# A change to a kernel

A Trainium2 kernel in raw Bass. Each change is traced through the code before it is run; then its result is given, and at the end why.

## The inputs

From the reference program:

~~~python
D_MODEL = 1024
BATCH = 1
SEQ = 512
DEPTH = 1
CHUNK = 64
Q_BLOCK = 128
EPS = 1e-6
H_A = 4
DH_A = 64
W_A = H_A * 2 * DH_A
H_B = 8
DH_B = 64
W_B = H_B * DH_B
H_I = 4
D_I = 64
TOPK_MAX = 256
N_MEM = 256
H_X = 4
DH_X = D_MODEL // H_X
N_GROUPS = 4
EXP_PER_GROUP = 8
N_EXPERTS = N_GROUPS * EXP_PER_GROUP
TOP_K_INNER = 2
D_EXPERT = 512
MOE_BLOCK = 256
IN_WIDTHS = (H_A * 2 * DH_A, H_A * 2 * DH_A, H_A * 2 * DH_A, H_B * DH_B, DH_B, DH_B, H_I * D_I, D_I, H_I)
D_IN = sum(IN_WIDTHS)
IN_SPLITS = tuple(sum(IN_WIDTHS[:i + 1]) for i in range(len(IN_WIDTHS) - 1))
kernel_name = "hybrid_diff_dsa_hiermoe_block"
_drawn_inputs = setup_inputs
def setup_inputs(seed: int = 0) -> dict:
    key = jax.random.key(seed)
    ks = jax.random.split(key, 32)
    def nrm(k, shape, scale):
        return jax.random.normal(k, shape, jnp.float32) * scale
    def gain(k, shape):
        return 1.0 + 0.02 * jax.random.normal(k, shape, jnp.float32)
    L, D = DEPTH, D_MODEL
    return {
        "x": nrm(ks[0], (BATCH, SEQ, D), 1.0),
        "mem": nrm(ks[1], (BATCH, N_MEM, D), 1.0),
        "mix_norm": gain(ks[2], (L, D)),
        "w_in": nrm(ks[3], (L, D, D_IN), D ** -0.5),
        "lam_q1": nrm(ks[4], (L, DH_A), 0.1),
        "lam_k1": nrm(ks[5], (L, DH_A), 0.1),
        "lam_q2": nrm(ks[6], (L, DH_A), 0.1),
        "lam_k2": nrm(ks[7], (L, DH_A), 0.1),
        "diff_subln": gain(ks[8], (L, 2 * DH_A)),
        "w_branch_a": nrm(ks[9], (L, W_A, D), W_A ** -0.5),
        "w_branch_b": nrm(ks[10], (L, W_B, D), W_B ** -0.5),
        "w_gate": nrm(ks[11], (L, D, 2 * D), D ** -0.5),
        "b_gate": nrm(ks[12], (L, 2 * D), 0.02),
        "w_out": nrm(ks[13], (L, D, D), D ** -0.5),
        "cross_norm": gain(ks[14], (L, D)),
        "mem_norm": gain(ks[15], (L, D)),
        "w_cq": nrm(ks[16], (L, D, D), D ** -0.5),
        "w_ckv": nrm(ks[17], (L, D, 2 * D), D ** -0.5),
        "w_co": nrm(ks[18], (L, D, D), D ** -0.5),
        "ffn_norm": gain(ks[19], (L, D)),
        "w_group": nrm(ks[20], (L, D, N_GROUPS), D ** -0.5),
        "b_group": nrm(ks[21], (L, N_GROUPS), 0.01),
        "w_router": nrm(ks[22], (L, D, N_EXPERTS), D ** -0.5),
        "b_router": nrm(ks[23], (L, N_EXPERTS), 0.01),
        "w1": nrm(ks[24], (L, N_EXPERTS, D, D_EXPERT), D ** -0.5),
        "w3": nrm(ks[25], (L, N_EXPERTS, D, D_EXPERT), D ** -0.5),
        "w2": nrm(ks[26], (L, N_EXPERTS, D_EXPERT, D), D_EXPERT ** -0.5),
        "final_norm": gain(ks[27], (D,)),
    }
def setup_inputs(seed=0):
    import zlib
    import numpy as np
    out = dict(_drawn_inputs(seed))
    spreads = {}
    factors = {'lam_q2': 2.759,
     'b_gate': 4.429,
     'cross_norm': 6.169,
     'mem_norm': 8.0,
     'b_group': 56.736,
     'b_router': 33.808,
     'final_norm': 9.706,
     'ffn_norm': 8.0}
    for name, (base, spread) in spreads.items():
        noise = np.random.default_rng([zlib.crc32(name.encode()), seed]).standard_normal(out[name].shape)
        drawn = base * np.exp(spread * noise) if base else spread * noise
        out[name] = __import__('jax').numpy.asarray(drawn.astype(out[name].dtype))
    for name, factor in factors.items():
        out[name] = (out[name] * factor).astype(out[name].dtype)
    return out
~~~

## The kernel

This version passes the check below. Parts that the changes do not touch are left out, as marked.

~~~python
import math
import concourse.bass as bass
from concourse import mybir
EPS = 1e-6
D = 1024
SEQ = 512
P = 128
KT = D // P
TT = SEQ // P
CHUNK = 64
H_A, DH_A = 4, 64
H_B, DH_B = 8, 64
# ... lines 13 to 17 left out
DH_X = D // H_X
# ... lines 19 to 35 left out
def build(nc, x, mem, mix_norm, w_in, lam_q1, lam_k1, lam_q2, lam_k2, diff_subln, w_branch_a, w_branch_b,
# ... lines 37 to 45 left out
    def at(name, shape, dtype, start, offset=0):
        return nc.alloc_sbuf_tensor_at(name, shape, dtype, offset=start + offset)
    KB = 1024
    R_RAW = region(48 * KB)
# ... lines 50 to 52 left out
    R_C = region(41 * KB)
    R_H = region(16 * KB)
# ... lines 55 to 77 left out
    vbwi = at("vbwi", [DH_B + H_I, SEQ], f32, R_B)
    qaT = at("qaT", [P, H_A, SEQ], f32, R_C)
    kaT = at("kaT", [P, H_A, SEQ], f32, R_C, 8 * KB)
    va = at("va", [P, TT, 512], f32, R_C, 16 * KB)
    qbT = at("qbT", [P, 4, SEQ], f32, R_C, 24 * KB)
    kbT = at("kbT", [P, SEQ], f32, R_C, 32 * KB)
    kiT = at("kiT", [P, SEQ], f32, R_C, 34 * KB)
    qiT = at("qiT", [P, 2, SEQ], f32, R_C, 36 * KB)
    vb = at("vb", [P, TT, DH_B], f32, R_C, 40 * KB)
# ... lines 87 to 93 stand in the diff
    mT_lo = at("mT_lo", [P, KT, N_MEM], f32r, R_C, 24 * KB)
    vc = at("vc", [P, MT, D], f32, R_C, 32 * KB)
    oT_hi = at("oT_hi", [P, KT, SEQ], f32r, R_C, 16 * KB)
    fT = at("fT", [P, KT, SEQ], f32, R_C, 16 * KB)
    gain_f = at("gain_f", [P, D], f32, R_C)
    gain_o = at("gain_o", [P, D], f32, R_C, 4 * KB)
    RT = 1988
    rt = at("rt", [P, RT], f32, R_C, 8 * KB)
    wr = at("wr", [P, KT, NG + NE], f32, R_C, 32 * KB)
    tri = at("tri", [P, P], bf16, R_C, 40 * KB)
    ones = at("ones", [P, P], bf16, R_C, 40 * KB + 256)
# ... lines 105 to 111 stand in the diff
    sg = at("sg", [P, DE], f32, R_C, 20 * KB)
    Hs = at("Hs", [P, DE], f32, R_C, 22 * KB)
    HT = at("HT", [P, 4, P], f32, R_C, 28 * KB)
    gg = at("gg", [P, DE], f32, R_C, 30 * KB)
    Yh = at("Yh", [P, D], f32r, R_C)
    Yl = at("Yl", [P, D], f32r, R_C, 32 * KB)
    S = at("S", [P, SEQ], f32r, R_C, 39 * KB)
# ... lines 119 to 146 left out
    sbuf = [[at(f"s{a}{m}", [P, SEQ], f32, R_RAW, (32, 36, 24)[a] * KB + 2 * KB * m) for m in (0, 1)]
            for a in range(3)]
    pT = [[at(f"pT{a}{m}", [P, TT, P], f32, R_RAW, (40, 28)[a] * KB + 2 * KB * m) for m in (0, 1)]
# ... lines 150 to 163 left out
    ident = small("ident", [P, P])
    cols = small("cols", [P, 49])
# ... lines 166 to 174 left out
    ssum = small("ssum", [P, 3, 4])
    rsum = small("rsum", [P, 3, 4])
# ... lines 177 to 245 left out
    CH_G = [fm_chunk(wg, 256 * j) for j in range(8)]
# ... lines 247 to 266 left out
    A_UNITS = [("A", qt, hd) for qt in range(TT) for hd in range(H_A)]
    B_UNITS = [("B", qt, pair) for qt in range(TT) for pair in range(H_B // 2)]
    UNITS = A_UNITS + B_UNITS
    steps = [("norm", "x"), ("cols",), ("split", 0)]
    steps += [("xT", k) for k in range(KT)] + [("split", 1), ("lambda",)]
    def fm(n, js=(0, 1)):
# ... lines 273 to 276 left out
    def tm(n, kind, between=()):
# ... lines 278 to 293 left out
    for n in CH_QA + CH_KA:
        for j in (0, 1):
# ... lines 296 to 298 left out
            if j == 1:
                steps.append(("split", n + 2))
            select(4)
    steps.append(("tm", CH_VA, "va", 0))
    select(5)
    steps += [("split", CH_VA + 2), ("score", 0), ("score", 1), ("tm", CH_VA, "va", 1)]
    select(5)
    steps += [("tmout", CH_VA, "va"), ("split", CH_VA + 3)]
    steps += [("exp", 0), ("exp", 1), ("score", 2)]
    for n in CH_QB:
        steps.append(("fm", n, 0))
        select(3)
        if n == CH_QB[1]:
            steps.append(("fin", 0))
        steps.append(("fm", n, 1))
        steps.append(("split", n + 2))
        select(3)
    YA_NORM = len(A_UNITS) + 2
    gate_tiles = [(CH_G[g // 2], g % 2) for g in range(2 * KT)]
    for u in range(len(UNITS)):
        steps.append(("tr", u))
        if u + 1 < len(UNITS):
            steps.append(("fin", u + 1))
        if u + 3 < len(UNITS):
            _, qt, _ = UNITS[u + 3]
            assert not any(q <= qt for _, q, _ in selecting) or UNITS[u + 3][0] == "A"
            steps.append(("score", u + 3))
        if u + 2 < len(UNITS):
            steps.append(("exp", u + 2))
        if u % 4 == 0 and u:
            steps.append(("split", CH_G[u // 4 - 1] + 2))
        if u < 2 * len(gate_tiles):
            n, j = gate_tiles[u // 2]
            steps.append(("fm" if u % 2 else "fm_half", n, j))
        steps.append(("av", u))
        select(1)
        if u == YA_NORM:
# ... lines 336 to 342 stand in the diff
        steps.append(("split", n + 2))
    steps.append(("norm", "mem"))
    tm(CH_WO[0], "wo0")
    n = CH_WO[1]
    steps += [("tm", n, "wo1", 0), ("split", n + 2)] + [("mT", k) for k in range(KT // 2)]
    steps += [("tm", n, "wo1", 1), ("tmout", n, "wo1")] + [("mT", k) for k in range(KT // 2, KT)]
    steps += [("split", n + 3), ("norm", "h1")]
    for n in CH_CK:
        fm(n)
    tm(CH_CV[0], "vc0")
    n = CH_CV[1]
    steps += [("tm", n, "vc1", 0), ("split", n + 2)] + [("cT", k) for k in range(KT // 2)]
    steps += [("tm", n, "vc1", 1), ("tmout", n, "vc1")] + [("cT", k) for k in range(KT // 2, KT)]
    steps.append(("split", n + 3))
    fm(CH_CQ[0])
    for hx in range(1, H_X):
        n = CH_CQ[hx]
        steps.append(("fm", n, 0))
# ... lines 361 to 364 left out
        steps += [("cfin", hx - 1), ("fm", n, 1), ("ctr", hx - 1), ("split", n + 2), ("cscore", hx)]
    steps += [("cav", H_X - 2), ("cfin", H_X - 1)]
    n = CH_CO[0]
    steps += [("tm", n, "co0", 0), ("ctr", H_X - 1), ("tm_last", n, "co0"), ("split", n + 2), ("cav", H_X - 1),
              ("tm", n, "co0", 1), ("tmout", n, "co0"), ("split", n + 3)]
# ... lines 370 to 372 left out
    steps = [s for s in steps if s[0] != "split" or s[1] < NCH]
    steps += [("norm", "h2"), ("rank",), ("x_at",)]
    use, fills = {}, [0]
    def fill(*key):
        use[key] = (fills[0] % 8, fills[0] // 8)
        fills[0] += 1
    for s in steps:
        kind = s[0]
        if kind == "fm_half":
            fill("fm", *s[1:])
        elif s in use:
            continue
        elif kind in ("cols", "xT", "mT", "cT", "fm", "vbwi", "vbwiT", "index", "yT", "rank", "x_at", "av"):
# ... lines 386 to 394 left out
        elif kind in ("score", "tr"):
            u = UNITS[s[1]]
            for m in range(1 if (kind, u[0]) == ("tr", "A") else 2):
                fill(kind, s[1], m)
        elif kind in ("merge", "cscore", "ctr", "cav"):
            for m in (0, 1):
                fill(*s, m)
    bank_uses = [max([n + 1 for b, n in use.values() if b == bank] or [0]) for bank in range(8)]
    sem = nc.alloc_semaphore
    bank_full = [sem(f"bank_full{b}") for b in range(8)]
    bank_free = [sem(f"bank_free{b}") for b in range(8)]
    raw_loaded = [sem(f"raw_loaded{s}") for s in range(RING)]
    e_loaded = [sem(f"e_loaded{s}") for s in range(NS)]
    w_hi, w_lo, half_used = sem("w_hi"), sem("w_lo"), sem("half_used")
    in_loaded, mem_loaded, h_loaded, gain_loaded = (sem(n) for n in ("in_loaded", "mem_loaded", "h_loaded", "gain_loaded"))
    x_loaded = [sem(f"x_loaded{t}") for t in range(TT)]
    const_done, keys_copied = sem("const_done"), sem("keys_copied")
    lam_sum, lam_exp = sem("lam_sum"), sem("lam_exp")
    router_scaled = sem("router_scaled")
    n_sum, n_mean, n_root, n_out = (sem(n) for n in ("norm_sum", "norm_mean", "norm_root", "norm_out"))
# ... lines 415 to 420 stand in the diff
    slots_done = sem("slots_done")
    dve_chain, act_chain, pool_chain = sem("dve_chain"), sem("act_chain"), sem("pool_chain")
    blk_loaded, xt_done, xt_kept, e_wused = sem("blk_loaded"), sem("xt_done"), sem("xt_kept"), sem("e_wused")
    sg_done, gg_done, h_done, turned, ht_kept = sem("sg_done"), sem("gg_done"), sem("h_done"), sem("turned"), sem("ht_kept")
    y_half, yh_kept, yl_kept, s_done = sem("y_half"), sem("yh_kept"), sem("yl_kept"), sem("s_done")
    comb_made, comb_added = sem("comb_made"), sem("comb_added")
    over_loaded, over_pe, over_act, over_dve = (sem(f"over_{n}") for n in ("loaded", "pe", "act", "dve"))
    xf_stored, x_tab, x_found = sem("xf_stored"), sem("x_tab"), sem("x_found")
    diag_made, rows_made, gate_tab, gates_found = sem("diag_made"), sem("rows_made"), sem("gate_tab"), sem("gates_found")
    rows_spread = sem("rows_spread")
    cleared = sem("cleared")
    over_seen, over_clear, over_tab, over_chain = sem("over_seen"), sem("over_clear"), sem("over_tab"), sem("over_chain")
    over_found, over_x, over_link = sem("over_found"), sem("over_x"), sem("over_link")
    over_read = sem("over_read")
    out_done = sem("out_done")
    NORMS, SUM_UPTO, OUT_UPTO, NORM_NO = {}, {}, {}, {}
    roots = [0]
    for name, tiles in (("x", TT), ("ya", 1), ("mem", MT), ("h1", TT), ("h2", TT), ("out", TT)):
        NORM_NO[name] = roots[0] + 1
        roots[0] += {"x": TT // 2, "h2": TT, "out": TT // 2}.get(name, 1)
        NORMS[name] = tiles
        OUT_UPTO[name] = sum(NORMS.values())
# ... lines 443 to 449 stand in the diff
    halves = [s[1] for s in steps if s[0] == "tm" and s[3] == 0]
    def used_when(n):
        if n in halves:
            return half_used, halves.index(n) + 1
        if n - 1 in halves:
# ... lines 455 to 457 left out
        elif n == CH_K:
            key = ("fm", n, 0)
        elif n in CH_BR:
            key = ("merge", n, 1, 1)
        else:
            key = ("fm", n, 1)
        return bank_full[use[key][0]], use[key][1] + 1
# ... lines 465 to 525 left out
    with block:
# ... lines 527 to 598 left out
        def _(pool):
# ... lines 600 to 604 left out
            link(pool.memset(ident[:, :], 0.0))
            link(pool.affine_select(out=ident[:, :], in_=ident[:, :], compare_op=ALU.not_equal, fill=1.0,
# ... lines 607 to 612 left out
                    places = row[:, BLK * half:BLK * half + BLK].rearrange("p (x m u) -> p x m u", m=8, u=4)
                    for odd, up, base in ((0, 1, 0), (1, -1, 15)):
                        pool.iota(places[:, :, :, odd::2], pattern=[[32 * rank, 2], [up * rank, 8], [16 * rank, 2]],
                                  base=base * rank + second * half, channel_multiplier=0, allow_small_or_imprecise_dtypes=True)
            for dst, pattern, base, up in ((pairs, [[2 * BLK, NQ]], 0, 0), (odd_e, [[0, NE // 2], [1, 2]], 0, 0), (p_col, [[0, 1]], 0, 1),
# ... lines 618 to 628 stand in the diff
            link(pool.affine_select(out=tri[:, :], in_=ones[:, :], compare_op=ALU.is_gt, fill=0.0,
                                    base=0, pattern=[[1, P]], channel_multiplier=-1))
            pool.iota(rt[:, 64:64 + NE], pattern=[[1, NE]], base=0, channel_multiplier=0,
                      allow_small_or_imprecise_dtypes=True).then_inc(const_done, 1)
            def take_pair(p):
# ... lines 634 to 661 left out
        def _(act):
            def tile_of(*key):
                b, n = use[key]
                act.wait_ge(bank_full[b], n + 1)
                return ps[b]
            def freed(*key):
                return bank_free[use[key][0]]
            def copied(*key):
                b, n = use[key]
                act.wait_ge(bank_free[b], n + 1)
# ... lines 672 to 700 left out
            for s in steps:
                kind = s[0]
                if kind == "cols":
                    p = tile_of(*s)
                    act.activation(cols[:, 0:40], p[:, 0:40], ACT.Copy)
                    act.activation(cols[:, 41:49], p[:, 41:49], ACT.Copy)
                    act.activation(cols[:, 40:41], p[:, 40:41], ACT.Copy, scale=1.0 - LAMBDA_INIT).then_inc(freed(*s), 1)
# ... lines 708 to 715 left out
                elif kind == "co":
                    t = s[1]
                    if t == 0:
                        act.activation(sqr[:, 15:16], ident[:, 0:1], ACT.Sqrt)
                    act.wait_ge(n_sum, SUM_UPTO["h1"] + t)
                    copied("tm", CH_CO[1], t)
# ... lines 722 to 728 left out
                elif kind == "split":
# ... lines 730 to 734 left out
                    act.activation(whi[n % 2][:, 0:w], raw[n % RING][:, 0:w], ACT.Copy).then_inc(w_hi, 1)
                elif kind in ("xT", "mT", "cT"):
                    k = s[1]
                    ncol = N_MEM if kind == "mT" else SEQ
                    dst, g0 = {"xT": (xT_hi, 0), "mT": (mT_hi, 16), "cT": (cT_hi, 8)}[kind]
                    p = tile_of(*s)
                    if s == ("xT", 0):
                        copied("cols")
# ... lines 743 to 754 stand in the diff
                                   tile_of(*s, 0)[:, :].rearrange("p (k n) -> p k n", n=P), ACT.Copy).then_inc(freed(*s, 0), 1)
                elif kind == "fm":
                    n, j = s[1:]
                    p = tile_of(*s)
                    if n == CH_K:
                        lower, upper = slice(0, 64), slice(64, P)
                        act.activation(kbT[lower, :], p[lower, :], ACT.Copy)
                        act.activation(kiT[upper, :], p[upper, :], ACT.Copy).then_inc(freed(*s), 1)
                        copied(*s)
                        act.dma_start(kiT[lower, :], kiT[upper, :]).then_inc(keys_copied, 16)
                        act.dma_start(kbT[upper, :], kbT[lower, :]).then_inc(keys_copied, 16)
                    elif n == CH_QI:
                        act.activation(qiT[:, j, :], p[:, :], ACT.Copy).then_inc(freed(*s), 1)
                    elif n in CH_QA:
                        act.activation(qaT[:, 2 * CH_QA.index(n) + j, :], p[:, :], ACT.Copy,
                                       scale=DH_A ** -0.5).then_inc(freed(*s), 1)
                    elif n in CH_KA:
                        act.activation(kaT[:, 2 * CH_KA.index(n) + j, :], p[:, :], ACT.Copy).then_inc(freed(*s), 1)
                    elif n in CH_QB:
                        act.activation(qbT[:, 2 * CH_QB.index(n) + j, :], p[:, :], ACT.Copy,
                                       scale=DH_B ** -0.5).then_inc(freed(*s), 1)
                    elif n in CH_G:
                        g = 2 * CH_G.index(n) + j
                        act.activation(gates[:, g, :], p[:, :], ACT.Identity,
                                       bias=cols[:, 24 + g:25 + g]).then_inc(freed(*s), 1)
                    elif n in CH_CK:
                        act.activation(kcT[:, 2 * CH_CK.index(n) + j, :], p[:, 0:N_MEM], ACT.Copy).then_inc(freed(*s), 1)
                    elif n in CH_CQ:
                        act.activation(qcT[:, 2 * CH_CQ.index(n) + j, :], p[:, :], ACT.Copy,
                                       scale=DH_X ** -0.5).then_inc(freed(*s), 1)
                elif kind == "vbwi":
                    act.activation(vbwi[:, :], tile_of(*s)[0:DH_B + H_I, :], ACT.Copy).then_inc(freed(*s), 1)
                elif kind == "vbwiT":
                    p = tile_of(*s)[:, 0:TT * 68].rearrange("p (t n) -> p t n", n=68)
                    act.activation(wi[:, :, :], p[:, :, 64:68], ACT.Copy, scale=H_I ** -0.5 * D_I ** -0.5)
                    act.activation(vb[:, :, :], p[:, :, 0:64], ACT.Copy).then_inc(freed(*s), 1)
                elif kind == "tmout" and s[2] in ("va", "vc0", "vc1"):
                    n, what = s[1:]
                    for t in range(MT if what != "va" else TT):
                        p = tile_of("tm", n, t)
                        dst = va[:, t, :] if what == "va" else vc[:, t, 512 * int(what[2]):512 * int(what[2]) + 512]
                        act.activation(dst, p[:, :], ACT.Copy).then_inc(freed("tm", n, t), 1)
                elif kind == "index":
                    qt, hd = s[1:]
                    q = (qt - 1) * H_I + hd
                    p = tile_of(*s)
                    if q >= 2:
                        act.wait_ge(index_added, q - 1)
                    act.activation(sbuf[1][q % 2][:, 0:kv(qt)], p[:, 0:kv(qt)], ACT.Relu).then_inc(freed(*s), 1)
                elif kind == "exp":
                    u = s[1]
                    _, qt, _ = UNITS[u]
                    for m in (0, 1):
                        act.wait_ge(max_done, 2 * u + m + 1)
# ... lines 809 to 814 stand in the diff
                    for m in range(1 if br == "A" else 2):
                        p = tile_of("tr", u, m)
                        if u >= 2:
                            tile_of("av", u - 2)
                        act.activation(pT[u % 2][m][:, 0:qt + 1, :], p[:, 0:kv(qt)].rearrange("p (s q) -> p s q", q=P),
                                       ACT.Copy).then_inc(freed("tr", u, m), 1)
                elif kind == "av":
                    u = s[1]
                    br, qt, j = UNITS[u]
                    if br == "A":
                        p = tile_of(*s)
                        act.activation(p[:, P:2 * P], p[:, 0:P], ACT.Square, scale=rsum[:, u % 3, 0:1],
# ... lines 827 to 832 stand in the diff
                    for g in (2 * s[1], KT + 2 * s[1]):
                        v = gates[:, g:g + 2, :].rearrange("p g n -> p (g n)")
                        act.activation(v, v, ACT.Sigmoid).then_inc(sig_done, 1)
                elif kind == "merge":
                    i = MERGES.index(s)
                    act.wait_ge(mg_sum, i + 1)
                    act.activation(mg_hi[:, i, :], gates[:, i, :], ACT.Copy).then_inc(mg_high, 1)
                elif kind == "cscore":
                    hx = s[1]
                    for m in (0, 1):
                        act.wait_ge(cmax_done, 2 * hx + m + 1)
                        for a in (0, 1):
                            qt = 2 * m + a
                            e = act.activation(cp[:, hx % 2, qt, :],
                                               ps[use[("cscore", hx, m)][0]][:, N_MEM * a:N_MEM * a + N_MEM],
                                               ACT.Exp, bias=nmax[:, hx % 2, qt:qt + 1],
                                               accum_out=ssum[:, hx % 2, qt:qt + 1])
                        e.then_inc(freed("cscore", hx, m), 1)
                elif kind == "ctr":
                    hx = s[1]
                    for m in range(MT):
                        p = tile_of("ctr", hx, m)
                        if hx >= 1:
                            tile_of("cav", hx - 1, 1)
                        act.activation(cpT[:, m, :], p[:, :], ACT.Copy).then_inc(freed("ctr", hx, m), 1)
                elif kind == "cav":
                    hx = s[1]
                    for m in (0, 1):
                        act.activation(oT_hi[:, 2 * hx + m, :], tile_of("cav", hx, m)[:, :], ACT.Copy).then_inc(act_hi, 1)
# ... lines 862 to 865 left out
            def rows_kept(p):
# ... lines 867 to 869 left out
                act.activation(XT[p % 2][:, 0:4, :], ps[0][:, :].rearrange("p (k n) -> p k n", n=P), ACT.Copy).then_inc(xt_kept, 1)
            def hidden(p):
# ... lines 872 to 874 left out
                act.activation(HT[:, :, :], ps[TURN_BANK[p]][:, :].rearrange("p (f n) -> p f n", n=P), ACT.Copy).then_inc(ht_kept, 1)
            def output(p):
                if p:
                    act.wait_ge(comb_made, NC * p)
                for n in (0, 1):
# ... lines 880 to 883 left out
                    act.activation(Yh[:, 512 * n:512 * n + 512], ps[4 + n][:, :], ACT.Copy).then_inc(yh_kept, 1)
            rows_kept(0)
            for p in range(NPAIR):
# ... lines 887 to 894 left out
                if p == 0:
                    act.wait_ge(slots_done, 1)
                    for k, bank in enumerate((3, 6)):
                        act.wait_ge(rows_made, k + 1)
                        act.activation(slot_row[:, k, :], ps[bank][:, :], ACT.Copy).then_inc(rows_spread, 1)
# ... lines 900 to 906 left out
            with act.If(n_over > 0):
                with act.Fori(NE, n_over + NE) as i:
# ... lines 909 to 915 left out
                    act.activation(Us_o[0:BLK, :], ps[2][0:BLK, :], ACT.Copy).then_inc(over_act, 1)
# ... lines 917 to 932 left out
        def _(dve):
# ... lines 934 to 938 left out
            def tile_of(*key):
                b, n = use[key]
                dve.wait_ge(bank_full[b], n + 1)
                return ps[b]
            def freed(*key):
                return bank_free[use[key][0]]
            def copied(*key):
                b, n = use[key]
                dve.wait_ge(bank_free[b], n + 1)
# ... lines 948 to 975 left out
            def norm_of_tile(name, t):
                dve.wait_ge(n_sum, SUM_UPTO[name] - TT + t + 1)
                inverse_root(name, D, slice(t, t + 1), t)
                dve.scalar_tensor_tensor(h[:, t, :], h[:, t, :], rs[:, t:t + 1], gain_o[:, :],
                                         ALU.mult, ALU.mult).then_inc(n_out, 1)
            for s in steps:
# ... lines 982 to 984 left out
                elif kind == "lambda":
# ... lines 986 to 992 left out
                    link(dve.tensor_tensor(neglam[:, 2:3], neglam[:, 1:2], neglam[:, 0:1], ALU.subtract))
                    link(dve.tensor_scalar(neglam[:, 0:1], neglam[:, 2:3], -LAMBDA_INIT, None, ALU.add))
                elif kind == "split":
# ... lines 996 to 998 left out
                    dve.tensor_tensor(wlo[n % 2][:, 0:w], raw[n % RING][:, 0:w],
                                      whi[n % 2][:, 0:w].bitcast(f32), ALU.subtract).then_inc(w_lo, 1)
                elif kind in ("xT", "mT", "cT"):
                    k = s[1]
                    ncol = N_MEM if kind == "mT" else SEQ
                    lo, hi, g0 = {"xT": (xT_lo, xT_hi, 0), "mT": (mT_lo, mT_hi, 16), "cT": (cT_lo, cT_hi, 8)}[kind]
                    dve.wait_ge(act_hi, T_NO[s])
# ... lines 1006 to 1019 stand in the diff
                    copied(*s)
                    r, w = sbuf[1][q % 2][:, 0:kv(qt)], work[qt][:, :]
                    if hd == 0:
                        dve.tensor_scalar(w, r, wi[:, qt, hd:hd + 1], None, ALU.mult).then_inc(index_added, 1)
                    else:
                        dve.scalar_tensor_tensor(w, r, wi[:, qt, hd:hd + 1], w, ALU.mult, ALU.add).then_inc(index_added, 1)
                    dve.wait_ge(index_added, q + 1)
                    if hd == H_I - 1:
                        link(dve.memset(work[qt][0:CHUNK, kv(qt) - CHUNK:kv(qt)], -BIG))
                elif kind == "topk":
# ... lines 1030 to 1033 left out
                    if r == NROUND - 1:
                        link(dve.tensor_scalar(w, w, TAKEN / 3, BIG, ALU.is_gt, ALU.mult))
                        link(dve.tensor_tensor(w, w, dist[:, SEQ - kv(qt):SEQ], ALU.add))
                elif kind == "score":
                    u = s[1]
                    br, qt, j = UNITS[u]
                    for m in (0, 1):
                        if br == "A" or qt == 0:
                            d = dist[:, SEQ - kv(qt):SEQ]
                        else:
                            d = work[qt][:, :]
                        slope = 2.0 ** (-8.0 * (j + 1) / H_A) if br == "A" else 2.0 ** (-8.0 * (2 * j + m + 1) / H_B)
                        p = tile_of("score", u, m)
                        b = sbuf[u % 3][m][:, 0:kv(qt)]
                        if u >= 3 and m == 0:
                            tile_of("tr", u - 3, 0 if UNITS[u - 3][0] == "A" else 1)
                        dve.scalar_tensor_tensor(b, d, -slope, p[:, 0:kv(qt)], ALU.mult, ALU.add).then_inc(freed("score", u, m), 1)
                        copied("score", u, m)
                        dve.tensor_reduce(nmax[:, u % 3, m:m + 1], b, AX.X, ALU.max, negate=True).then_inc(max_done, 1)
                elif kind == "fin":
                    u = s[1]
                    br, qt, _ = UNITS[u]
                    dve.wait_ge(exp_done, 2 * u + 2)
                    if u >= 3:
                        copied("av", u - 3)
                    if br == "A":
                        link(dve.reciprocal(rsum[:, u % 3, 0:2], ssum[:, u % 3, 0:2]))
                        link(dve.tensor_scalar(rsum[:, u % 3, 2:3], rsum[:, u % 3, 1:2], neglam[:, 0:1],
                                               ssum[:, u % 3, 0:1], ALU.mult, ALU.mult))
# ... lines 1063 to 1078 stand in the diff
                    y = ya[:, :, :].rearrange("p t (j n) -> p (t j) n", n=P)
                    dve.tensor_tensor(y, y, rs[:, 0:16].unsqueeze(2).to_broadcast([P, 16, P]), ALU.mult).then_inc(n_out, 1)
                elif kind == "merge":
                    i = MERGES.index(s)
                    dve.wait_ge(sig_done, 2 * (i // 2) + 2)
                    g0, g1 = gates[:, i, :], gates[:, KT + i, :]
                    dve.tensor_tensor(g0, tile_of(*s, 0)[:, :], g0, ALU.mult).then_inc(freed(*s, 0), 1)
                    dve.tensor_tensor(g1, tile_of(*s, 1)[:, :], g1, ALU.mult).then_inc(freed(*s, 1), 1)
                    copied(*s, 0)
                    copied(*s, 1)
                    dve.tensor_tensor(g0, g0, g1, ALU.add).then_inc(mg_sum, 1)
                    dve.wait_ge(mg_high, i + 1)
                    dve.tensor_tensor(mg_lo[:, i, :], g0, mg_hi[:, i, :].bitcast(f32), ALU.subtract).then_inc(mg_low, 1)
                elif kind == "co":
                    t = s[1]
                    v = h[:, t, 512:1024]
                    dve.tensor_tensor(v, tile_of("tm", CH_CO[1], t)[:, :], v, ALU.add).then_inc(freed("tm", CH_CO[1], t), 1)
                    if t == 0:
                        dve.wait_ge(gain_loaded, 16 * 6)
                        dve.tensor_tensor(wr[:, :, :], wr[:, :, :],
                                          cols[:, 41:49].unsqueeze(2).to_broadcast([P, KT, NG + NE]),
# ... lines 1100 to 1105 left out
                elif kind == "fT":
                    t = s[1]
                    dve.tensor_copy(fT[:, 4:8, P * t:P * t + P],
                                    tile_of(*s, 1)[:, :].rearrange("p (k n) -> p k n", n=P)).then_inc(freed(*s, 1), 1)
                elif kind == "hn":
                    t = s[1]
                    dve.wait_ge(n_sum, SUM_UPTO["h2"] - TT + t + 1)
                    inverse_root("h2", D, slice(t, t + 1), t)
# ... lines 1114 to 1117 left out
                elif kind == "tmout" and s[2][:2] in ("wo", "co"):
                    n, what = s[1:]
                    half = int(what[2])
                    if what == "wo0":
                        dve.wait_ge(h_loaded, 16)
                    for t in range(TT):
                        v = h[:, t, 512 * half:512 * half + 512]
                        dve.tensor_tensor(v, tile_of("tm", n, t)[:, :], v, ALU.add).then_inc(freed("tm", n, t), 1)
# ... lines 1126 to 1138 left out
                elif kind == "cav":
                    hx = s[1]
                    for m in (0, 1):
                        dve.wait_ge(act_hi, len(T_NO) + 2 * hx + m + 1)
                        dve.tensor_tensor(oT_lo[:, 2 * hx + m, :], tile_of("cav", hx, m)[:, :],
                                          oT_hi[:, 2 * hx + m, :].bitcast(f32), ALU.subtract).then_inc(freed("cav", hx, m), 1)
            wide = [P, TT, NG + NE]
            p = tile_of("logits")[:, 0:TT * (NG + NE)].rearrange("p (t n) -> p t n", t=TT)
            dve.tensor_tensor(r_log, p, rs[:, 0:TT].unsqueeze(2).to_broadcast(wide), ALU.mult).then_inc(freed("logits"), 1)
# ... lines 1148 to 1159 left out
            dve.tensor_tensor(r_gdif, gl, r_gmax.unsqueeze(2).to_broadcast([P, TT, NG]), ALU.subtract).then_inc(route_in, 1)
# ... lines 1161 to 1168 left out
            dve.tensor_tensor(r_d2, r_m2, r_m1, ALU.subtract).then_inc(route_in, 1)
# ... lines 1170 to 1196 left out
            dve.tensor_scalar(x_at[:, :], tile_of("x_at")[:, 0:NE // 2], float(NONE_AT), None, ALU.add).then_inc(x_found, 1)
            p = tile_of("rank")[:, 0:(TT + 1) * NE].rearrange("p (t e) -> p t e", e=NE)
            dve.tensor_copy(r_rank, p).then_inc(freed("rank"), 1)
# ... lines 1200 to 1218 left out
            dve.tensor_tensor(diag[:, :, :], ident[:, :].unsqueeze(1).to_broadcast(wide),
                              slot_f[:, :].unsqueeze(2).to_broadcast(wide), ALU.mult).then_inc(diag_made, 1)
# ... lines 1221 to 1246 left out
            def rest(p):
                for n in (0, 1):
                    dve.wait_ge(yh_kept, 2 * p + n + 1)
                    c = slice(512 * n, 512 * n + 512)
                    dve.tensor_tensor(Yl[:, c], ps[4 + n][:, :], Yh[:, c].bitcast(f32), ALU.subtract).then_inc(yl_kept, 1)
# ... lines 1252 to 1351 left out
        def _(pe):
            def opened(*key):
                b, n = use[key]
                if n:
                    pe.wait_ge(bank_free[b], n)
# ... lines 1357 to 1359 left out
            def copied(*key):
                b, n = use[key]
                pe.wait_ge(bank_free[b], n + 1)
# ... lines 1363 to 1375 left out
            for s in steps:
                kind = s[0]
                if kind == "cols":
                    pe.wait_ge(const_done, 1)
                    for t in range(TT):
                        pe.wait_ge(n_out, t + 1)
                        if t == TT - 1:
                            pe.wait_ge(in_loaded, 16 * 10)
                            pe.transpose(opened("cols")[:, 0:49], crows[:, :], ident[0:49, 0:49]).then_inc(full("cols"), 1)
                        for k in range(KT - 1):
                            ins = pe.transpose(opened("xT", k)[:, P * t:P * t + P], xrow[:, t, P * k:P * k + P], ident[:, :])
                            if t == TT - 1:
                                ins.then_inc(full("xT", k), 1)
                elif s[0] == "xT" and s[1] < KT - 1:
                    pass
                elif kind == "fT":
                    t = s[1]
                    copied("tm", CH_CO[1], t)
                    for half in (0, 1):
                        o = opened(*s, half)
                        for k in range(4):
                            kk = 4 * half + k
                            ins = pe.transpose(o[:, P * k:P * k + P], h[:, t, P * kk:P * kk + P], ident[:, :])
                        ins.then_inc(full(*s, half), 1)
                elif kind == "co":
# ... lines 1401 to 1404 left out
                    for k in range(4):
                        a = slice(P * t, P * t + P)
                        ins = product(ps[use["tm", n, t][0]][:, :], oT_hi[:, 4 + k, a], oT_lo[:, 4 + k, a],
                                      bhi[:, k, :], blo[:, k, :], False, k == 3)
                    ins.then_inc(full("tm", n, t), 1)
                elif kind in ("xT", "mT", "cT"):
                    name, src = {"xT": ("x", xrow), "mT": ("mem", mrow), "cT": ("h1", hn)}[kind]
                    k = s[1]
                    if k == 0:
                        pe.wait_ge(n_out, OUT_UPTO[name])
                    o = opened(*s)
                    for t in range(NORMS[name]):
# ... lines 1417 to 1430 stand in the diff
                    halved = ("fm_half", n, j) in steps
                    if n in CH_CK:
                        bhi, blo, ncol, src = mT_hi, mT_lo, N_MEM, "mT"
                    elif n in CH_CQ:
                        bhi, blo, ncol, src = cT_hi, cT_lo, SEQ, "cT"
                    else:
                        bhi, blo, ncol, src = xT_hi, xT_lo, SEQ, "xT"
# ... lines 1438 to 1442 left out
                    o = (ps[use["fm", n, j][0]] if halved and kind == "fm" else opened("fm", n, j))[:, 0:ncol]
                    ahi, alo = wview(n)
                    c = slice(P * j, P * j + P)
                    for k in ks:
                        if j == 0 and n in (CH_K, CH_CK[0], CH_CQ[0]):
                            copied(src, k)
                        ins = product(o, ahi[:, k, c], alo[:, k, c], bhi[:, k, :], blo[:, k, :], k == 0, k == KT - 1)
                    if kind == "fm":
                        ins.then_inc(full(*s), 1)
                elif kind == "vbwi":
# ... lines 1453 to 1455 left out
                    for k in range(KT):
                        ins = product(o[0:DH_B + H_I, :], ahi[:, k, :], alo[:, k, :], xT_hi[:, k, :], xT_lo[:, k, :],
                                      k == 0, k == KT - 1)
                    ins.then_inc(full(*s), 1)
                elif kind == "vbwiT":
                    copied("vbwi")
                    o = opened(*s)
                    for t in range(TT):
                        ins = pe.transpose(o[:, 68 * t:68 * t + 68], vbwi[:, P * t:P * t + P],
                                           ident[0:DH_B + H_I, 0:DH_B + H_I])
# ... lines 1466 to 1506 left out
                elif kind == "index":
                    qt, hd = s[1:]
                    if (qt, hd) == (1, 0):
                        pe.wait_ge(keys_copied, 32)
                        for j in (0, 1):
                            copied("fm", CH_QI, j)
                        copied("vbwiT")
                    a = slice(64 * (hd % 2), 64 * (hd % 2) + 64)
                    pe.matmul(opened(*s)[:, 0:kv(qt)], qiT[a, hd // 2, P * qt:P * qt + P], kiT[a, 0:kv(qt)],
                              start=True, stop=True).then_inc(full(*s), 1)
                elif kind == "score":
                    u = s[1]
                    br, qt, j = UNITS[u]
                    if (qt, j) == (0, 0):
                        for n in CH_QA + CH_KA if br == "A" else CH_QB:
                            for jj in (0, 1):
                                copied("fm", n, jj)
                    for m in (0, 1):
                        a = slice(64 * m, 64 * m + 64)
                        q = (qaT if br == "A" else qbT)[a, j, P * qt:P * qt + P]
                        k = kaT[a, j, 0:kv(qt)] if br == "A" else kbT[a, 0:kv(qt)]
                        pe.matmul(opened("score", u, m)[:, 0:kv(qt)], q, k, start=True, stop=True).then_inc(full("score", u, m), 1)
                elif kind == "tr":
                    u = s[1]
                    br, qt, _ = UNITS[u]
                    pe.wait_ge(fin_done, u + 1)
                    for m in range(1 if br == "A" else 2):
                        o = opened("tr", u, m)
                        for k in range(qt + 1):
                            ins = pe.transpose(o[:, P * k:P * k + P], sbuf[u % 3][m][:, P * k:P * k + P], ident[:, :])
                        ins.then_inc(full("tr", u, m), 1)
                elif kind == "av":
                    u = s[1]
                    br, qt, j = UNITS[u]
                    if u == 0:
                        for t in range(TT):
                            copied("tm", CH_VA, t)
# ... lines 1544 to 1553 stand in the diff
                    if j == 0:
                        pe.wait_ge(w_lo, n + 1)
                    ahi, alo = wview(n)
# ... lines 1557 to 1564 stand in the diff
                                          k == 0, k == 3)
                        ins.then_inc(full(*s, m), 1)
                elif kind == "cscore":
                    hx = s[1]
                    for n in (CH_CK if hx == 0 else []) + [CH_CQ[hx]]:
                        for j in (0, 1):
                            copied("fm", n, j)
# ... lines 1572 to 1579 left out
                elif kind == "ctr":
                    hx = s[1]
                    pe.wait_ge(cfin_done, hx + 1)
                    for m in range(MT):
                        o = opened("ctr", hx, m)
                        for qt in range(TT):
                            ins = pe.transpose(o[:, P * qt:P * qt + P], cp[:, hx % 2, qt, P * m:P * m + P], ident[:, :])
                        ins.then_inc(full("ctr", hx, m), 1)
                elif kind == "cav":
                    hx = s[1]
                    if hx == 0:
                        for n, _ in (CH_CV[0], 0), (CH_CV[1], 0):
                            for t in range(MT):
                                copied("tm", n, t)
                    for m in range(MT):
                        copied("ctr", hx, m)
# ... lines 1596 to 1622 left out
                elif kind == "x_at":
                    o = opened(*s)
                    pe.wait_ge(x_tab, 1)
                    pair_table(o[:, 0:NE // 2], one_lane, slice(0, P), (by_p, by_tile)).then_inc(full(*s), 1)
# ... lines 1627 to 1682 left out
            def body(p):
# ... lines 1684 to 1692 left out
                else:
# ... lines 1694 to 1697 left out
                    pe.matmul(ps[4][:, NE // 2:NE // 2 + 1], lane[:, :], ident[:, 0:1], start=True, stop=True).then_inc(gates_found, 1)
# ... lines 1699 to 1715 left out
            for b in range(8):
                if bank_uses[b] and b != use["x_at",][0]:
                    pe.wait_ge(bank_free[b], bank_uses[b])
# ... lines 1719 to 1789 left out
~~~

## The check

Each version is built for the chip and then run in the instruction-level simulator with its race detector on. The run must end, and the outputs must be finite and agree with the reference within bounds. A version can fail by a data race, a semaphore race, a deadlock, NaN or inf, wrong values, a read of memory that it has not written, or a refusal by the build. The simulator fills memory that was never written with NaN and refuses most reads of bytes that still belong to an earlier tile.

## Change 1, to the kernel above

~~~diff
--- before.py
+++ after.py
@@ -87,7 +87,7 @@
     yaT_hi = at("yaT_hi", [P, 4, SEQ], f32r, R_C)
     yaT_lo = at("yaT_lo", [P, 4, SEQ], f32r, R_C, 8 * KB)
     ybT_hi = at("ybT_hi", [P, 4, SEQ], f32r, R_C, 16 * KB)
-    ybT_lo = at("ybT_lo", [P, 4, SEQ], f32r, R_C, 24 * KB)
+    ybT_lo = at("ybT_lo", [P, 4, SEQ], f32r, R_H, 8 * KB)
     mrow = at("mrow", [P, MT, D], f32, R_C)
     kcT = at("kcT", [P, KT, N_MEM], f32, R_C, 8 * KB)
     mT_hi = at("mT_hi", [P, KT, N_MEM], f32r, R_C, 16 * KB)
@@ -105,7 +105,6 @@
     M_bf = at("M_bf", [P, TT, NE], bf16, R_C, 40 * KB + 512)
     xrow = at("xrow", [P, TT, D], f32, R_H)
     ya = at("ya", [P, TT, 512], f32, R_H)
-    yb = at("yb", [P, TT, 512], f32, R_H, 8 * KB)
     h = at("h", [P, TT, D], f32, R_H)
     blk = at("blk", [P, D], f32, R_C, 16 * KB)
     XT = [at(f"XT{b}", [P, KT, P], f32, R_C, (24, 8)[b] * KB) for b in (0, 1)]
@@ -336,7 +335,7 @@
             steps.append(("yanorm",))
         if YA_NORM + 2 <= u < YA_NORM + 6:
             steps.append(("yT", "a", u - YA_NORM - 2))
-    steps += [("yT", "b", j) for j in range(4)] + [("split", CH_G[-1] + 2)] + [("sigmoid", i) for i in range(KT // 2)]
+    steps += [("split", CH_G[-1] + 2)] + [("sigmoid", i) for i in range(KT // 2)]
     for n in CH_BR:
         for j in (0, 1):
             steps.append(("merge", n, j))
@@ -415,6 +414,7 @@
     act_hi = sem("act_hi")
     index_added = sem("index_added")
     max_done, exp_done, fin_done = sem("max_done"), sem("exp_done"), sem("fin_done")
+    sum_inverted = sem("sum_inverted")
     sig_done, mg_sum, mg_high, mg_low = sem("sig_done"), sem("mg_sum"), sem("mg_high"), sem("mg_low")
     cmax_done, cfin_done = sem("cmax_done"), sem("cfin_done")
     onehots, route_in, route_exp = sem("onehots"), sem("route_in"), sem("route_exp")
@@ -443,7 +443,7 @@
         SUM_UPTO[name] = sum(n for a, n in NORMS.items() if a != "ya")
     T_NO = {}
     for s in steps:
-        if s[0] in ("xT", "yT", "mT", "cT"):
+        if s[0] in ("xT", "yT", "mT", "cT") or s[0] == "av" and UNITS[s[1]][0] == "B":
             T_NO[s] = len(T_NO) + 1
     def kv(qt):
         return P * (qt + 1)
@@ -618,11 +618,9 @@
                                            (tile_col, [[0, TOPK], [P, TT]], -NONE_AT, 0),
                                            (blocks_o, [[1, 2], [2, NOQ]], 0, 0)):
                 pool.iota(dst[:, :], pattern=pattern, base=base, channel_multiplier=up, allow_small_or_imprecise_dtypes=True)
-            b, n = use[("yT", "b", 3)]
-            pool.wait_ge(bank_free[b], n + 1)
-            pool.dma_start(h[:, :, :], x[0].rearrange("(t p) n -> p t n", p=P)).then_inc(h_loaded, 16)
             pool.wait_ge(mg_low, len(MERGES))
             pool.dma_start(mrow[:, :, :], mem[0].rearrange("(t p) n -> p t n", p=P)).then_inc(mem_loaded, 16)
+            pool.dma_start(h[:, :, :], x[0].rearrange("(t p) n -> p t n", p=P)).then_inc(h_loaded, 16)
             b, n = use[LAST_CAV]
             pool.wait_ge(bank_full[b], n + 1)
             link(pool.memset(ones[:, :], 1.0))
@@ -743,12 +741,8 @@
                     act.activation(dst[:, k, :], p[:, 0:ncol], ACT.Copy,
                                    scale=cols[:, g0 + k:g0 + k + 1]).then_inc(act_hi, 1)
                 elif kind == "yT":
-                    br, j = s[1:]
-                    p = tile_of(*s)
-                    if br == "a":
-                        act.activation(yaT_hi[:, j, :], p[:, :], ACT.Copy, scale=cols[:, 40:41]).then_inc(act_hi, 1)
-                    else:
-                        act.activation(ybT_hi[:, j, :], p[:, :], ACT.Copy).then_inc(act_hi, 1)
+                    j = s[2]
+                    act.activation(yaT_hi[:, j, :], tile_of(*s)[:, :], ACT.Copy, scale=cols[:, 40:41]).then_inc(act_hi, 1)
                 elif kind == "fT":
                     t = s[1]
                     act.activation(fT[:, 0:4, P * t:P * t + P],
@@ -809,6 +803,14 @@
                         b = sbuf[u % 3][m][:, 0:kv(qt)]
                         act.activation(b, b, ACT.Exp, bias=nmax[:, u % 3, m:m + 1],
                                        accum_out=ssum[:, u % 3, m:m + 1]).then_inc(exp_done, 1)
+                elif kind == "fin" and UNITS[s[1]][0] == "B":
+                    u = s[1]
+                    qt = UNITS[u][1]
+                    act.wait_ge(sum_inverted, u - len(A_UNITS) + 1)
+                    for m in (0, 1):
+                        b = sbuf[u % 3][m][:, 0:kv(qt)]
+                        ins = act.activation(b, b, ACT.Copy, scale=rsum[:, u % 3, m:m + 1])
+                    ins.then_inc(fin_done, 1)
                 elif kind == "tr":
                     u = s[1]
                     br, qt, _ = UNITS[u]
@@ -827,6 +829,8 @@
                                        accum_out=ss[:, H_A * qt + j:H_A * qt + j + 1])
                         act.activation(ya[:, qt, P * j:P * j + P], tile_of(*s)[:, 0:P], ACT.Copy,
                                        scale=rsum[:, u % 3, 0:1]).then_inc(freed(*s), 1)
+                    else:
+                        act.activation(ybT_hi[:, j, P * qt:P * qt + P], tile_of(*s)[:, 0:P], ACT.Copy).then_inc(act_hi, 1)
                 elif kind == "yanorm":
                     root("ya", slice(0, 16))
                 elif kind == "sigmoid":
@@ -1006,14 +1010,10 @@
                     dve.scalar_tensor_tensor(lo[:, k, :], tile_of(*s)[:, 0:ncol], cols[:, g0 + k:g0 + k + 1],
                                              hi[:, k, :].bitcast(f32), ALU.mult, ALU.subtract).then_inc(freed(*s), 1)
                 elif kind == "yT":
-                    br, j = s[1:]
+                    j = s[2]
                     dve.wait_ge(act_hi, T_NO[s])
-                    if br == "a":
-                        dve.scalar_tensor_tensor(yaT_lo[:, j, :], tile_of(*s)[:, :], cols[:, 40:41],
-                                                 yaT_hi[:, j, :].bitcast(f32), ALU.mult, ALU.subtract).then_inc(freed(*s), 1)
-                    else:
-                        dve.tensor_tensor(ybT_lo[:, j, :], tile_of(*s)[:, :], ybT_hi[:, j, :].bitcast(f32),
-                                          ALU.subtract).then_inc(freed(*s), 1)
+                    dve.scalar_tensor_tensor(yaT_lo[:, j, :], tile_of(*s)[:, :], cols[:, 40:41],
+                                             yaT_hi[:, j, :].bitcast(f32), ALU.mult, ALU.subtract).then_inc(freed(*s), 1)
                 elif kind == "index":
                     qt, hd = s[1:]
                     q = (qt - 1) * H_I + hd
@@ -1063,16 +1063,15 @@
                         p0, p1 = (sbuf[u % 3][m][:, 0:kv(qt)] for m in (0, 1))
                         dve.scalar_tensor_tensor(p0, p1, rsum[:, u % 3, 2:3], p0, ALU.mult, ALU.add).then_inc(fin_done, 1)
                     else:
-                        dve.reciprocal(rsum[:, u % 3, 0:2], ssum[:, u % 3, 0:2]).then_inc(fin_done, 1)
-                        dve.wait_ge(fin_done, u + 1)
+                        dve.reciprocal(rsum[:, u % 3, 0:2], ssum[:, u % 3, 0:2]).then_inc(sum_inverted, 1)
                 elif kind == "av":
                     u = s[1]
                     br, qt, j = UNITS[u]
                     if br == "B":
-                        p = tile_of(*s)[:, 0:2 * DH_B].rearrange("p (m n) -> p m n", m=2)
-                        dve.tensor_tensor(yb[:, qt, P * j:P * j + P].rearrange("p (m n) -> p m n", m=2), p,
-                                          rsum[:, u % 3, 0:2].unsqueeze(2).to_broadcast([P, 2, DH_B]),
-                                          ALU.mult).then_inc(freed(*s), 1)
+                        c = slice(P * qt, P * qt + P)
+                        dve.wait_ge(act_hi, T_NO[s])
+                        dve.tensor_tensor(ybT_lo[:, j, c], tile_of(*s)[:, 0:P], ybT_hi[:, j, c].bitcast(f32),
+                                          ALU.subtract).then_inc(freed(*s), 1)
                 elif kind == "yanorm":
                     copied("av", len(A_UNITS) - 1)
                     inverse_root("ya", 2 * DH_A, slice(0, 16))
@@ -1417,14 +1416,12 @@
                         ins = pe.transpose(o[:, P * t:P * t + P], src[:, t, P * k:P * k + P], ident[:, :])
                     ins.then_inc(full(*s), 1)
                 elif kind == "yT":
-                    br, j = s[1:]
-                    if s == ("yT", "b", 0):
-                        copied("av", len(UNITS) - 1)
+                    j = s[2]
                     if s == ("yT", "a", 0):
                         pe.wait_ge(n_out, OUT_UPTO["ya"])
                     o = opened(*s)
                     for t in range(TT):
-                        ins = pe.transpose(o[:, P * t:P * t + P], (ya if br == "a" else yb)[:, t, P * j:P * j + P], ident[:, :])
+                        ins = pe.transpose(o[:, P * t:P * t + P], ya[:, t, P * j:P * j + P], ident[:, :])
                     ins.then_inc(full(*s), 1)
                 elif kind in ("fm", "fm_half"):
                     n, j = s[1:]
@@ -1544,10 +1541,14 @@
                     o = opened(*s)
                     for m in range(1 if br == "A" else 2):
                         copied("tr", u, m)
-                        for k in range(qt + 1):
-                            v = va[:, k, P * j:P * j + P] if br == "A" else vb[:, k, :]
-                            ins = pe.matmul(o[:, DH_B * m:DH_B * m + (P if br == "A" else DH_B)], pT[u % 2][m][:, k, :], v,
+                    for k in range(qt + 1):
+                        if br == "A":
+                            ins = pe.matmul(o[:, 0:P], pT[u % 2][0][:, k, :], va[:, k, P * j:P * j + P],
                                             start=(k == 0), stop=(k == qt))
+                        else:
+                            for m in (0, 1):
+                                ins = pe.matmul(o[DH_B * m:DH_B * m + DH_B, 0:P], vb[:, k, :], pT[u % 2][m][:, k, :],
+                                                start=(k == 0), stop=(k == qt))
                     ins.then_inc(full(*s), 1)
                 elif kind == "merge":
                     _, n, j = s
@@ -1557,8 +1558,10 @@
                     c = slice(P * j, P * j + P)
                     for m, (bhi, blo) in enumerate(((yaT_hi, yaT_lo), (ybT_hi, ybT_lo))):
                         if n == CH_BR[0] and j == 0:
-                            for jj in range(4):
-                                copied("yT", "ab"[m], jj)
+                            for jj in range(4 * (1 - m)):
+                                copied("yT", "a", jj)
+                            if m:
+                                copied("av", len(UNITS) - 1)
                         o = opened(*s, m)[:, :]
                         for k in range(4):
                             ins = product(o, ahi[:, 4 * m + k, c], alo[:, 4 * m + k, c], bhi[:, k, :], blo[:, k, :],
~~~

### Trace

1. Diff in order:
   - `ybT_lo` moves from R_C+24K to R_H+8K. `yb` is deleted.
   - The `("yT","b",j)` steps go, which removes four bank fills.
   - Semaphore `sum_inverted` is added.
   - `T_NO` also counts B-unit `av` steps.
   - Pool loads `h` after the `mg_low` wait and after `mrow`; the old `yT b 3` wait goes.
   - ACT `yT` handles branch a only. ACT gains a B `fin` (scales `sbuf` in place, increments `fin_done`) and a B `av` (writes `ybT_hi`).
   - DVE `yT` handles a only. DVE B `fin` increments `sum_inverted`. DVE B `av` writes `ybT_lo`.
   - PE `yT` handles a only. PE B `av` produces the transposed output. PE `merge` waits on `av` 31.

2. Shape of the new matmul. `vb[:, k, :]` is [128 keys, 64] stationary and `pT[u % 2][m][:, k, :]` is [128 keys, 128 queries] moving, so the output is [64, 128] in `o[64m:64m+64, 0:P]`. Old `yb` column P*j+64m+n becomes partition 64m+n of `ybT[:, j, :]`, with query columns P*qt..P*qt+127. That equals the old transpose of `yb`. Start partitions 0 and 64 are legal column tiles, and both operands are f32 as before.

3. Do the two interleaved groups in one bank destroy each other? At qt=3 the order is k=0 m=0 start, k=0 m=1 start, k=1 m=0 and so on. The Trainium skill's PSUM page states that the first matmul's clear covers the bank times only the 32-partition quadrants written. m=0 owns quadrants 0-1 and m=1 owns 2-3. The second start leaves the first group's bits alone, so accumulation is right. At qt=0 each group is a single start/stop matmul. The A arm keeps `pT[u % 2][0]`, columns 0:P and k 0..qt, its former sum.

4. Normalisation order. B unit 16: DVE waits `exp_done` 34, then `reciprocal` raises `sum_inverted` to 1. ACT waits 16-16+1 = 1 and scales m=0, then m=1, by `rsum[:, 1, m:m+1]`; the last one increments `fin_done`. The in-place reads of ACT's own exp output are covered through `exp_done` and `sum_inverted`. Unit 31 waits 16, and 16 B units supply it. Rows scaled before the product give the same value as a product scaled afterwards.

5. Can `fin_done`, raised now by two engines, satisfy a wait with the wrong increment? DVE gives 1..16 for the A units. ACT's 17th follows `sum_inverted` ≥ 1, which comes from a DVE instruction behind fin 15's `scalar_tensor_tensor` on a strict-FIFO queue. PE's tr 15 waits 16 and tr 16 waits 17. The increments form one chain; no alternate one can fill a count.

6. Slot reuse. DVE `fin` u writes `rsum[u%3]` after `copied("av", u-3)`. That free follows the PE product, then tr, then `fin_done`, so ACT's read of the slot is finished. `score` u overwrites `sbuf[u%3]` after the last `tr` of u-3 is full, and that lies behind ACT's scaling. `ssum[u%3]` is rewritten by exp u+3, which waits for `max_done` of a score that DVE issues after its fin u. For u=16: fin 16 is issued in iteration 15, score 19 in iteration 16, exp 19 in iteration 17. Closed.

7. Cycle search in iteration 16. ACT: tr 16, fin 17, exp 18, fm, av 16. DVE: fin 17, score 19, av 16. ACT fin 17 needs DVE fin 17, which needs exp 17 (ACT, iteration 15) and av 14 freed by ACT earlier. DVE av 16 needs `act_hi` from ACT av 16, whose inputs are PE av 16 and tr 16's copies. All edges go to earlier steps. In iteration 31 no fin or score follows, so the end adds no edge.

8. `act_hi` numbering. `xT` gives 1..8; av 16..19 give 9..12; av 20 gives 13 and yT a 0 gives 14, because `av` precedes `yT` in an iteration. ACT walks the same steps, with one increment per counted step. The printed `cav` wait uses `len(T_NO) + 2*hx + m + 1`, which tracks the enlarged total: 12 extra entries net, matched by 16 new increments less four removed.

9. PSUM readers in B `av`: ACT copies after `bank_full`, then DVE waits `act_hi` before reading the same bank, and only DVE frees. ACT and DVE never overlap there, and PE reopens the bank after the free.

10. SBUF bytes. `ybT_hi` occupies R_C 16-24K, the bytes of `va`. Its first write, at av 16, follows `bank_full` of av 16. PE matmuls complete in order, so av 15's read of `va` is over. `qbT` at 24-32K is still needed by scores 17..31, and `ybT_lo` no longer sits there. `ybT_lo` takes R_H 8-16K; `ya` is 0-8K, 4*512*4 = 8192 bytes each. `xrow` was consumed long before through the xT banks, and `yb` is gone. Every qt 0..3 and j 0..3 piece is written: 16 units cover 4 by 4 blocks.

11. Is `h` loaded over live `ybT_lo` or `ya`? Pool waits `mg_low` = all merges. Each merge on DVE waited for both PE products, so PE's reads of `ybT_lo` are over, and `ya` was transposed before merge 0 (`copied("yT","a",jj)`). DVE's `wo0` still waits `h_loaded` 16 before touching `h`. The merges do not need `h`, so nothing circles back.

12. PE `merge` 0: m=0 runs `range(4)` over yT a; m=1 runs `range(0)` and then `copied("av", 31)`. DVE frees that bank after its lo subtraction and after `act_hi` for hi. DVE order covers units 16..30, and `act_hi` covers ACT's.

13. Removing four fills shifts later banks by four; distances between later fills are unchanged. Does a fixed bank then collide? A count from the visible list puts `rank` near bank 3 and `x_at` near bank 4, against 7 and 0 before. Fixed uses include `ps[0]`, banks 3 and 6, and `ps[4]`. DVE reads `x_at` and `rank`, and only afterwards makes `diag`. Rows in 3 and 6 come from `diag`, and the gate columns in `ps[4]` use DVE-made tables by name (`gate_tab`). The final loop waits for the other banks and takes its exception from `use["x_at",]`. The lines that wait on `gate_tab` are left out, so the `ps[4]` case rests on data flow.

14. Forecast: no failing place was found. The riskiest access is the interleaved accumulation at partitions 0-63 and 64-127 of one bank, closed by the quadrant-wise clear; next is the `h` load over `ybT_lo`, closed by `pool.wait_ge(mg_low, len(MERGES))`. A small remainder lies in the bank shift. The version is expected to pass.

Verdict before the run: it passes the check (chance of passing: 87 in 100).

### Result

The version failed with a data race.

~~~text
RaceCondition: Single-core race (core 0)
READ(gates_72) without proper synchronization with prior op WRITE(gates_72) which is Activation instruction #292, but this READ is only synchronized with Activation instructions through #291.
Prior Instruction I-1390 : ACT Activation wait:S[bank_full1]>=26 out=[dt.float32@gates_72_set+7680:[[8192, 128], [1, 512]]] in=[dt.float32@ps1_set:[[512, 128], [1, 512]], dt.float32@cols_171_set+39:[[49, 128], [1, 1]], 1, 0] func=ActivationFunctionType.Identity  update:S[bank_free1]++1
Current Instruction I-1403 : ACT Activation out=[dt.float32@gates_72_set+7168:[[8192, 128], [1, 1024]]] in=[dt.float32@gates_72_set+7168:[[8192, 128], [1, 1024]], 0, 1, 0] func=ActivationFunctionType.Sigmoid  update:S[sig_done]++1
~~~

## Trying a fix

The message concerns one engine and no step of the trace looked there. Prior I-1390 is ACT's gate copy writing `gates` at +7680 = 15*512, so g = 15, `("fm", CH_G[-1], 1)`, freeing bank 1. Current I-1403 is `Sigmoid` at +7168 over 1024 columns: tiles 14 and 15, `KT + 2 * s[1]` with s[1] = 3. ACT's wait for `av` 31 reaches back only through the `tr` 31 copies, which PE awaited; the gate copy stands after them, matching #292 against #291. Deleting the `("yT", "b", j)` steps set it off, since they stood between that copy and the sigmoids with their waits. A repair must make ACT see its own gate copy complete. `copied` at the sigmoid names exactly that producer, for both pairs read, without restoring four fills.

~~~diff
--- before.py
+++ after.py
@@ -836,4 +836,5 @@
                 elif kind == "sigmoid":
                     for g in (2 * s[1], KT + 2 * s[1]):
+                        copied("fm", CH_G[g // 2], 1)
                         v = gates[:, g:g + 2, :].rearrange("p g n -> p (g n)")
                         act.activation(v, v, ACT.Sigmoid).then_inc(sig_done, 1)
~~~

For even g, key `("fm", CH_G[g // 2], 1)` is tile g+1, copied after tile g on the same engine, so its `bank_free` count covers both tiles read. ACT itself raises that count in an earlier step, so no cycle arises. Later increments of the bank follow PE's reopening wait and cannot fill the count. What remains is a second fault hidden by the first, chiefly around the shifted banks near `x_at` or the later `h` load. Chance of passing: 80 in 100.

The patched version passed the check.

The run confirms that ordering the sigmoid behind the gate copy ends the race, and that no other fault shows in the check; the patched version was not run on a chip. It is a cure and keeps all of change 1. No run showed the other seven waits to be needed; the message named one pair only.

## Why change 1 failed

The rule comes from the message: an ACT read must be ordered, by a wait or an explicit drain, behind ACT's own earlier write of the same bytes. Before the change, the fourth deleted fill, `("yT", "b", 3)`, was the eighth after the gate tile's and reused its bank: `opened` waited on the tile's free, and ACT's `tile_of` on that fill. For a chip, the Trainium skill's vector page calls a same-engine read after a write unsafe without a semaphore. The stale reads it reports are of neighbouring instructions, and one Vector instruction in between removed them; here the `av` 31 copy and several sigmoids stand between the two, so the run shows the missing order and not a stale read on a chip.

The trace in hindsight. No step visited the sigmoid. Step 1 lists "The `("yT","b",j)` steps go, which removes four bank fills", but the waits that left with them on ACT were never listed. Step 13 says "distances between later fills are unchanged" and looks only at banks after the change. It skips the distance that mattered: from the g = 15 gate tile forward. That tile's fill is made at u = 30; with its bank as b, av 30 takes b+1, tr 31 takes b+2 and b+3, av 31 takes b+4, and the deleted steps took b+5, b+6, b+7 and b again.

Step 5 leans on "a strict-FIFO queue" for completion order between DVE instructions; the skill states FIFO for the queue. The conclusion of step 5 holds on another ground too: ACT's `tr` 15 waits for PE's transposes, which stand behind PE's wait for `fin_done` 16, and only then does ACT reach `fin` 16, so its increment is ordered after that wait. The numbering in step 8 recounts correctly. Step 7 lists an ACT "fm" in iteration 16, but `("fm" if u % 2 else "fm_half", n, j)` makes that step `fm_half`, for which the printed ACT code has no branch, and it omits the `split` step that `u % 4 == 0` adds; neither slip bears on this race. Step 10 says that `qbT` is still needed by scores 17..31; PE issues score 19 before `av` 16, so when `ybT_hi` is first written only scores 20..31 are still to come, and the reason for moving `ybT_lo` stands.

To carry over. When a change deletes steps that fill rotating PSUM banks, list each bank reuse they caused and ask which earlier access, on the same engine or another, was ordered only through it. Then look at the later accesses to the same bytes, those on the same engine included.
